# A change to a kernel

A Trainium2 kernel in Tile. Each change is traced through the code before it is run; then its result is given, and at the end why.

## The inputs

From the reference program:

~~~python
D_MODEL = 1024
BATCH = 1
SEQ = 1024
DEPTH = 1
DEC_BATCH = 8
DEC_SEQ = 16
PAST_LEN = 256
CHUNK = 64
EPS = 1e-6
CONV_W = 4
A_WIDTH = D_MODEL // 4
B_WIDTH = D_MODEL // 2
C_WIDTH = D_MODEL - A_WIDTH - B_WIDTH
A_HEADS = 4
A_HEAD_DIM = A_WIDTH // A_HEADS
LRU_C = 8.0
B_HEAD_DIM = 64
B_HEADS = B_WIDTH // B_HEAD_DIM
B_GROUPS = 2
B_HPG = B_HEADS // B_GROUPS
B_STATE = 128
B_CONV_DIM = B_WIDTH + 2 * B_GROUPS * B_STATE
C_HEADS = 4
C_KDIM = C_WIDTH // C_HEADS
C_VDIM = C_WIDTH // C_HEADS
D_FF = ((-(-8 * D_MODEL // 3)) + 255) // 256 * 256
SPLIT_SIZES = (A_WIDTH, A_WIDTH, B_WIDTH, B_CONV_DIM, B_HEADS, C_WIDTH, C_WIDTH, C_WIDTH, C_WIDTH)
SPLIT_IDX = tuple(int(v) for v in np.cumsum(SPLIT_SIZES)[:-1])
IN_COLS = sum(SPLIT_SIZES)
kernel_name = "hymba_rglru_ssd_hgrn2_stream_step"
~~~

The reference program's inputs, by name, type and shape:

~~~text
x_prompt: float32 [1, 1024, 1024]
x_sample: float32 [8, 16, 1024]
state_rglru_conv: float32 [1, 8, 3, 256]
state_rglru_h: float32 [1, 8, 256]
state_ssd_conv: float32 [1, 8, 3, 1024]
state_ssd: float32 [1, 8, 8, 64, 128]
state_hgrn: float32 [1, 8, 4, 64, 64]
norm1_w: float32 [1, 1024]
w_in: float32 [1, 1024, 3080]
rglru_conv_w: float32 [1, 4, 256]
rglru_conv_b: float32 [1, 256]
rglru_wa: float32 [1, 4, 64, 64]
rglru_ba: float32 [1, 256]
rglru_wx: float32 [1, 4, 64, 64]
rglru_bx: float32 [1, 256]
rglru_lambda: float32 [1, 256]
ssd_conv_w: float32 [1, 4, 1024]
ssd_conv_b: float32 [1, 1024]
ssd_dt_bias: float32 [1, 8]
ssd_a_log: float32 [1, 8]
ssd_d: float32 [1, 8]
ssd_norm_w: float32 [1, 512]
hgrn_lb: float32 [1, 256]
hgrn_norm_w: float32 [1, 256]
w_out: float32 [1, 1024, 1024]
norm2_w: float32 [1, 1024]
w_ffn_gate: float32 [1, 1024, 2816]
w_ffn_up: float32 [1, 1024, 2816]
w_ffn_down: float32 [1, 2816, 1024]
final_norm_w: float32 [1024]
~~~

## The kernel

This version passes the check below. Parts that the changes do not touch are left out, as marked.

~~~python
from contextlib import ExitStack
import numpy as np
import concourse.bass as bass
import concourse.tile as tile
from concourse import mybir
from concourse import bacc as _bacc
from concourse._compat import with_exitstack
from concourse.bass_utils import run_bass_kernel_spmd
F32 = mybir.dt.float32
F32R = mybir.dt.float32r
BF16 = mybir.dt.bfloat16
U8 = mybir.dt.uint8
AF = mybir.ActivationFunctionType
ALU = mybir.AluOpType
P = 128
D = 1024
KD = 8
NCHUNK = 3
TPC = 3
CH = TPC * P
NT = NCHUNK * TPC
NTOK = NT * P
NB = 8
DS = 16
DFF = 2816
NF = DFF // P
EPS = 1e-6
NLEV = 7
CORR = [1.0, 1.0 / 3, 1.0 / 5, 1.0 / 7, 1.0 / 9, 1.0 / 11, 1.0 / 13, 1.0 / 15]
V_N1, V_N2, V_CWA, V_CBA, V_BA, V_BX, V_LAM, V_CWB, V_CBB, V_FN = 0, 8, 16, 24, 26, 28, 30, 32, 64, 72
NV = 80
M_UP, M_US, M_BONE, M_SEQ, M_HS, M_RS = 0, 128, 256, 384, 392, 394
NM = 522
POS = [3, 0, 1, 2, 4, 5, 6, 7, 8]
TCARGS = dict(schedule_with_timeline_sim=True)
MPR = 2000
SB = 6
XB = 2
FM = 3
PB = dict(a=2, b=2, c=3, d=1)
TQ = 1
SQ = 1
PRI = 3000
WV = 4
# ... lines 45 to 61 left out
    return np.concatenate([np.eye(P, dtype=np.float32), np.ones((P, P), np.float32), m], 1), lev
@with_exitstack
def hybrid_step(ctx, tc, xT, xTp, vec, rows, nrow, wch, wtk0, wtk1, wout, wgate, wup, wdown,
# ... lines 65 to 67 left out
    V, S, G, T = nc.vector, nc.scalar, nc.gpsimd, nc.tensor
    dma = nc.sync.dma_start
    cp = ctx.enter_context(tc.tile_pool(name="cp", bufs=1))
    xp = ctx.enter_context(tc.tile_pool(name="xp", bufs=1))
    wp = ctx.enter_context(tc.tile_pool(name="wp", bufs=3))
    io = ctx.enter_context(tc.tile_pool(name="io", bufs=1))
    ps = ctx.enter_context(tc.tile_pool(name="ps", bufs=1, space=bass.MemoryType.PSUM))
    dp = ctx.enter_context(tc.tile_pool(name="dp", bufs=1, space=bass.MemoryType.DRAM))
    ffd = dp.tile([NF // 2, P, 7 * NTOK // 2], F32, tag="ffd", name="ffd")
    x1d = dp.tile([P, KD, NTOK], F32, tag="x1d", name="x1d")
    xbcd = dp.tile([NT, P, 8 * P], F32, tag="xbcd", name="xbcd")
    zd = dp.tile([NT, P, 512], F32, tag="zd", name="zd")
    vod = dp.tile([NT, P, 512], F32, tag="vod", name="vod")
    qkbd = dp.tile([NT, P, 6 * P], F32, tag="qkbd", name="qkbd")
    mixd = dp.tile([NCHUNK, P, 2, KD, CH], F32, tag="mixd", name="mixd")
    ad = dp.tile([72, P], F32, tag="acd", name="acd")
    p1 = tc.tile_pool(name="p1", bufs=1)
    cio = cp.tile([P, 2 * P], F32, name="cio")
    vc = cp.tile([P, NV], F32, name="vc")
    cst = cp.tile([P, 4], F32, name="cst")
# ... lines 88 to 90 left out
    ident, ones = cio[:, 0:P], cio[:, P:2 * P]
# ... lines 92 to 94 left out
    rstd1 = cp.tile([P, NT], F32, name="rstd1")
    rrow = cp.tile([P, NTOK], F32, name="rrow")
    def bank(tag, name, shape):
        n = int(np.prod(shape))
        t = ps.tile([P, 512], F32, tag=tag, name=name, bufs=PB[tag])
        v = t[:, 0:n]
        if len(shape) == 2:
            v = v.rearrange("p (a b) -> p a b", b=shape[1])
        elif len(shape) == 3:
            v = v.rearrange("p (a b c) -> p a b c", b=shape[1], c=shape[2])
        return v
    def mm(out, lhsT, rhs, start=True, stop=True):
        T.matmul(out, lhsT, rhs, start=start, stop=stop)
    def mm3(out, a, b, start, stop):
        (ah, al), (bh, bl) = a, b
        T.matmul(out, ah, bh, start=start, stop=False)
        T.matmul(out, ah, bl, start=False, stop=False)
        T.matmul(out, al, bh, start=False, stop=stop)
    def feed():
        return tc.high_priority(offset=PRI)
    wcount, pcount, bcount = [0], [0, 0], [0]
    def load_w(src, n, name, spare=False):
        raw = wp.tile([P, 1056], F32, tag="wraw", name=f"wr_{name}", bufs=2)
        if spare:
            hi, lo = [pg.tile([P, 1024], F32R, tag=t, name=f"wx_{t}") for t in ("s1p", "g1")]
        else:
            hi = wp.tile([P, 1056], F32R, tag="whi", name=f"wh_{name}")
            lo = wp.tile([P, 1056], F32R, tag="wlo", name=f"wl_{name}")
# ... lines 123 to 129 left out
    def wk(w, k, n):
        return w[0][:, k * n:(k + 1) * n], w[1][:, k * n:(k + 1) * n]
    def powc(out, x, c):
        n = x.shape[1]
        G.tensor_tensor(out, x, cst[:, c:c + 1].to_broadcast([P, n]), ALU.pow)
    def rstd_from(out, ss, n):
        V.tensor_scalar(out, ss, 1.0 / n, EPS, ALU.mult, ALU.add)
        powc(out, out, 0)
    def split(dst_hi, dst_lo, src, eng):
        S.activation(dst_hi, src, AF.Copy)
        eng.tensor_tensor(dst_lo, src, dst_hi.bitcast(F32), ALU.subtract)
    pr = p1.__enter__()
    cm = pr.tile([P, NM], F32, name="cm")
    lev = pr.tile([P, NLEV, 64], U8, name="lev")
    rw = pr.tile([P, 24], F32, name="rw")
    nwr = pr.tile([P, 768], F32, name="nwr")
    wbd = pr.tile([P, 4, P], F32, name="wbd")
# ... lines 147 to 149 left out
    st = {}
    def load_cm():
        if "cm" not in st:
            st["cm"] = dma(cio, cmat[:, 0:2 * P])
    def row_scale(rs, sq, c, name):
        load_cm()
        pc = bank("d", f"pss{name}", [TPC])
# ... lines 157 to 160 left out
        dg = io.tile([P, CH], F32, tag="tq", name=f"dg{name}", bufs=TQ)
        for i in range(TPC):
            V.tensor_scalar(dg[:, i * P:(i + 1) * P], ident, rs[:, i:i + 1], None, ALU.mult)
        pb = bank("d", f"prr{name}", [CH])
        mm(pb, ones, dg)
        V.tensor_copy(rrow[:, c * CH:(c + 1) * CH], pb)
    def add_sq(sq, x, k, name, eng):
        if k == 0:
            S.activation(sq, x, AF.Square)
        else:
            tq = io.tile([P, CH], F32, tag="tq", name=f"tq{name}_{k}", bufs=TQ)
            S.activation(tq, x, AF.Square)
            eng.tensor_tensor(sq, sq, tq, ALU.add)
    def slot(c, name, dt=F32R):
        return xp.tile([P, 2, KD, CH], dt, tag=f"hT{c}", name=name)
    def norm1(c):
# ... lines 177 to 179 left out
        for k in range(0, KD, 3):
            n = min(3, KD - k)
            x = pr.tile([P, 3, CH], F32, tag="S", name=f"xk{c}_{k}", bufs=SB)
# ... lines 183 to 195 left out
    def ch_tile(m, name):
        w = st.pop(("w", name), None) or load_w(wch[m], 1024, name)
        for c in range(NCHUNK):
            hT = st["hT", c]
            tg = "a"
            if name[0] in "fq":
                tg = "aabbccc"[pcount[0] % 7]
                pcount[0] += 1
            pm = bank(tg, f"pm{name}_{c}", [CH])
            for k in range(KD):
                mm3(pm, wk(w, k, P), (hT[:, 0, k, :], hT[:, 1, k, :]), k == 0, k == KD - 1)
            yield c, pm
    def tok_piece(w, n, name, ts=range(NT)):
        for t in ts:
            hT, i = st["hT", t // TPC], t % TPC
            pm = bank("a", f"pt{name}_{t}", [n])
            for k in range(KD):
                mm3(pm, (hT[:, 0, k, i * P:(i + 1) * P], hT[:, 1, k, i * P:(i + 1) * P]),
                    wk(w[k // 4], k % 4, n), k == 0, k == KD - 1)
            yield t, pm
    def stile(name, dt=F32):
        return pr.tile([P, NTOK], dt, tag="S", name=name, bufs=SB)
    def plain_tile(m, name):
        out = stile(name)
        for c, pm in ch_tile(m, name):
            cs = slice(c * CH, (c + 1) * CH)
            with feed():
                V.tensor_tensor(out[:, cs], pm, rrow[:, cs], ALU.mult)
        return out
    def conv_tile(m, q, cw, cb, name):
        out = stile(name)
        raw = pr.tile([P, NB * 19 + 3 + 1024], F32, tag="raw", name=f"raw{name}")
        rs = raw[:, 0:NB * 19].rearrange("p (b s) -> p b s", s=19)
# ... lines 229 to 231 left out
        for c, pm in ch_tile(m, name):
# ... lines 233 to 249 left out
    def mix_a(j):
# ... lines 251 to 261 left out
        S.activation(t4, t1, AF.Exp, bias=sp2[:, 2 + j:3 + j], scale=sp2[:, 2 + j:3 + j])
        S.activation(t1, t1, AF.Tanh, bias=sp2[:, j:j + 1], scale=sp2[:, j:j + 1])
# ... lines 264 to 271 left out
        sm = pr.tile([P, NB], F32, tag="sm", name=f"sm{j}")
# ... lines 273 to 285 left out
        S.activation(t4, t4, AF.Tanh, scale=float(np.sqrt(2.0 / np.pi)))
# ... lines 287 to 293 left out
    def to_tiles(dst, src):
        dma(dst.rearrange("t p s -> p t s"), src.rearrange("p (t s) -> p t s", s=P))
# ... lines 296 to 298 left out
        S.activation(ct, f, AF.Tanh, scale=0.5)
        S.activation(ct, ct, AF.Abs)
        S.activation(ct, ct, AF.Ln, bias=cst[:, 1:2], scale=0.5)
# ... lines 302 to 309 left out
    def proj_q(j):
        q = plain_tile(12 + j, f"q{j}")
        S.activation(q, q, AF.Silu)
        to_tiles(qkbd[:, :, j * P:(j + 1) * P], q)
    def proj_vdt():
        w = [load_w(wtk0[h], 1056, f"t0{h}") for h in range(2)]
        for t, pm in tok_piece(w, 264, "v"):
            r = rstd1[:, t:t + 1]
            sg = pr.tile([P, 256], F32, tag="stg", name=f"vs{t}", bufs=2)
            with feed():
                V.scalar_tensor_tensor(dtr[:, t * 8:t * 8 + 8], pm[:, 0:8], r, dtb, ALU.mult, ALU.add)
                S.activation(sg, pm[:, 8:264], AF.Copy, scale=r)
                dma(vod[t, :, 0:256], sg)
    def proj_gate(w, name, dst, ts=range(NT)):
        for t, pm in tok_piece(w, 256, name, ts):
            sg = pr.tile([P, 256], F32, tag="stg", name=f"gs{name}{t}", bufs=2)
            th = pr.tile([P, 256], F32, tag="th", name=f"th{name}{t}", bufs=2)
            with feed():
                S.activation(sg, pm, AF.Copy, scale=rstd1[:, t:t + 1])
                S.activation(th, sg, AF.Tanh, scale=0.5)
                V.scalar_tensor_tensor(sg, th, 1.0, sg, ALU.add, ALU.mult)
                dma(dst[t], sg)
    def proj_og():
        w = [load_w(wtk1[2, h], 1024, f"t3{h}") for h in range(2)]
        proj_gate(w, "og", vod[:, :, 256:512])
    def proj_z():
        for c in range(NCHUNK):
            for g in range(2):
                w = [load_w(wtk1[g, h], 1024, f"t1{g}{h}{c}") for h in range(2)]
                proj_gate(w, f"z{g}", zd[:, :, g * 256:g * 256 + 256], range(c * TPC, (c + 1) * TPC))
    def proj_xbc():
        for m in range(8):
            x = conv_tile(4 + m, 2 + m, [vc[:, V_CWB + j * 8 + m:V_CWB + j * 8 + m + 1] for j in range(4)],
                          vc[:, V_CBB + m:V_CBB + m + 1], f"b{m}")
            with feed():
                S.activation(x, x, AF.Silu)
            to_tiles(xbcd[:, :, m * P:(m + 1) * P], x)
    def halves(ap, m):
        v = ap.rearrange("p j (b two m) -> p (j b) two m", two=2, m=m)
        return v[:, :, 0, :], v[:, :, 1, :]
    def mix_c(t):
        samp, first = t == 0, t == 1
        qkb = pr.tile([P, 6, P], F32, tag="ld1", name=f"qkb{t}", bufs=2)
        dma(qkb.rearrange("p a s -> p (a s)"), qkbd[t])
        vo = pr.tile([P, 512], F32, tag="ld2", name=f"vo{t}", bufs=2)
# ... lines 355 to 359 left out
        for lg in range(l0, NLEV, 2):
            ls = range(lg, min(lg + 2, NLEV))
            W = pr.tile([P, 2, 2, P], F32, tag="W", name=f"W{t}_{lg}", bufs=2)
# ... lines 363 to 370 left out
            Q = qbd[(lg // 2) % 2]
# ... lines 372 to 387 left out
        qe = pr.tile([P, 2, P], F32, tag="qe", name=f"qe{t}")
        ke = pr.tile([P, 2, P], F32, tag="ke", name=f"ke{t}")
# ... lines 390 to 393 left out
        d0 = pr.tile([P, 4], F32, tag="d0", name=f"d0{t}")
# ... lines 395 to 397 left out
        ebl = pr.tile([P, 2, nb], F32, tag="ebl", name=f"ebl{t}")
        bv = bt.rearrange("p j (b s) -> p (j b) s", s=w)
# ... lines 400 to 405 left out
        qx = pr.tile([P, 2, P], F32, tag="qx", name=f"qx{t}")
# ... lines 407 to 411 left out
        kt = pr.tile([P, 256], F32, tag="kt", name=f"kt{t}")
        S.activation(kt, pk.rearrange("p a b -> p (a b)"), AF.Copy)
        po = [bank("c", f"po{t}_{r}", [2, 64]) for r in range(2)]
        if samp:
            sc0 = pr.tile([P, 2, NB, 64], F32, tag="S", name="sc0", bufs=SB)
# ... lines 417 to 430 left out
        if samp:
            V.tensor_tensor(sc0.rearrange("p j b v -> p (j b) v"), sc0.rearrange("p j b v -> p (j b) v"),
                            ebl.rearrange("p j b -> p (j b)").unsqueeze(2).to_broadcast([P, 16, 64]), ALU.mult)
            for j in range(2):
                pn = bank("c", f"pnc{j}", [NB, 64])
                for hh in range(2):
                    h = 2 * j + hh
                    for b in range(0, NB, 4):
                        vm = pr.tile([P, 4, 64], F32, tag="th", name=f"vm{h}{b}", bufs=2)
# ... lines 440 to 455 left out
        o = pr.tile([P, 4, 64], F32, tag="oc", name=f"oc{t}")
# ... lines 457 to 461 left out
        ss = pr.tile([P, 1], F32, tag="ssc", name=f"ssc{t}", bufs=2)
# ... lines 463 to 466 left out
        pm = bank("d", f"pmc{t}", [2, P])
        for j in range(2):
            T.transpose(pm[:, j, :], of[:, j * P:(j + 1) * P], ident)
        mo = pr.tile([P, 2, 2, P], F32R, tag="mo", name=f"mo{t}")
# ... lines 471 to 491 left out
    NH = 8 * NT
    def ssd_steps():
# ... lines 494 to 497 left out
        pb = bank("d", "pacs", [2, NH])
# ... lines 499 to 509 left out
        at = pr.tile([NH, P], F32, tag="sm2", name="acT")
        V.tensor_copy(at, pt[0:NH, :])
        dma(ad, at)
        dab = pr.tile([P, NB, 8], F32, tag="oc", name="dab")
# ... lines 514 to 518 left out
    def mix_b(t, last):
        samp, first = t == 0, t == 1
# ... lines 521 to 523 left out
        cs = slice(i * P, (i + 1) * P)
        bcount[0] += 1
        if bcount[0] % 2:
            wk6 = [pr.tile([P, 1024], F32, tag="S", name=f"wb{t}_{j}", bufs=SB) for j in range(6)]
# ... lines 528 to 534 left out
        for g in range(2):
            L = wk6[2][:, g * 512:g * 512 + 512].rearrange("p (h s) -> p h s", s=P)
# ... lines 537 to 554 left out
        for g in range(2):
            L = Lg[g]
# ... lines 557 to 566 left out
        if samp:
            for b in range(NB):
# ... lines 569 to 575 left out
                bm = pr.tile([P, 2, P], F32, tag="ke", name=f"bm{b}")
# ... lines 577 to 596 left out
        py = bank("c", f"py{t}", [8, 64])
        for h in range(8):
            mm(py[:, h, :], Lg[h // 4][:, h % 4, :], xd[:, h, :])
        if not first:
            for g in range(2):
                V.tensor_tensor(xq[:, g * 4:g * 4 + 4, :], pis[g].rearrange("p (h d) -> p h d", d=64),
                                ex[:, t * 8 + g * 4:t * 8 + g * 4 + 4].unsqueeze(2).to_broadcast([P, 4, 64]),
                                ALU.mult)
            G.tensor_tensor(yv, yv, xq, ALU.add)
# ... lines 606 to 608 left out
        ss = pr.tile([P, 2], F32, tag="ssb", name=f"ssb{t}", bufs=2)
        jk = xq.rearrange("p h d -> p (h d)")
        for g in range(2):
            S.activation(jk[:, g * 256:g * 256 + 256], yf[:, g * 256:g * 256 + 256], AF.Square,
                         accum_out=ss[:, g:g + 1])
        rstd_from(ss, ss, 256)
        for g in range(2):
            V.scalar_tensor_tensor(yf[:, g * 256:g * 256 + 256], yf[:, g * 256:g * 256 + 256], ss[:, g:g + 1],
                                   nwr[:, g * 256:g * 256 + 256], ALU.mult, ALU.mult)
        pm = bank("d", f"pmb{t}", [4, P])
        for k in range(4):
            T.transpose(pm[:, k, :], yf[:, k * P:(k + 1) * P], ident)
        if last:
            mT = st["mT", c]
            split(mT[:, 0, 2:6, cs], mT[:, 1, 2:6, cs], pm, V)
        else:
            mo = wk6[5].bitcast(F32R).rearrange("p (a k s) -> p a k s", a=2, s=P)
            split(mo[:, 0], mo[:, 1], pm, V)
            for hl in range(2):
                dma(mixd[c, :, hl, 2:6, cs], mo[:, hl].bitcast(F32))
        if t == NT - 1:
            dma(o_psb, Sb)
    def mixt(c):
        mT = slot(2 - c, f"mT{c}")
        st["mT", c] = mT
        for hl in range(2):
            for ks in ((0, 2), (6, 8)):
                G.dma_start(mT[:, hl, ks[0]:ks[1], :], mixd[c, :, hl, ks[0]:ks[1], :])
        for hl in range(2):
            G.dma_start(mT[:, hl, 2:6, 0:2 * P], mixd[c, :, hl, 2:6, 0:2 * P])
    def w_out(c):
        mT = st["mT", c]
        cs = slice(c * CH, (c + 1) * CH)
        sq = io.tile([P, CH], F32, tag="sq", name=f"sq2{c}", bufs=SQ)
        for m in range(KD):
            if m % 3 == 0:
                xg = io.tile([P, 1280], F32, tag="xTin", name=f"xr{c}_{m}", bufs=XB)
                n = min(3, KD - m)
                dma(xg[:, 0:n * CH], xTp[c, :, m * CH:(m + n) * CH])
            xr = xg[:, m % 3 * CH:(m % 3 + 1) * CH]
            w = load_w(wout[m], 1024, f"o{m}{c}")
            pm = bank("a", f"pw{c}_{m}", [CH])
            for k in range(KD):
                mm3(pm, wk(w, k, P), (mT[:, 0, k, :], mT[:, 1, k, :]), k == 0, k == KD - 1)
            with feed():
                V.tensor_tensor(xr, xr, pm, ALU.add)
                dma(x1d[:, m, cs], xr)
                add_sq(sq, xr, m, f"2{c}", V)
        r = io.tile([P, TPC], F32, tag="r2", name=f"r2_{c}", bufs=2)
        row_scale(r, [sq], c, f"2{c}")
    with feed():
        dma(vc, vec)
        st["w", "f0"] = load_w(wch[14], 1024, "f0")
        norm1(0)
    dma(cm, cmat[:, 2 * P:])
    levf = pr.tile([P, NLEV, 64], F32, tag="raw", name="levf")
    dma(levf, clev)
    V.tensor_copy(lev, levf)
    dma(rw, rows.to_broadcast([P, 24]))
    dma(nwr, nrow.to_broadcast([P, 768]))
    G.memset(wbd, 0.0)
    for hh in range(2):
        dma(wbd[hh * 64:hh * 64 + 64, :, hh * 64:hh * 64 + 64], wabd[hh * 64:hh * 64 + 64])
    cvs = pr.tile([P, 10, NB, 3], F32, name="cvs")
    dma(cvs[:, 0:2], sca)
    dma(cvs[:, 2:10], scb)
    cvp = pr.tile([P, 10, 3], F32, name="cvp")
    h0t = pr.tile([P, 2, NB], F32, name="h0t")
    dma(h0t, h0)
    hca = pr.tile([P, 2], F32, name="hca")
    hb = cp.tile([P, 4], F32, name="hb")
    V.tensor_scalar(hb, vc[:, V_BA:V_BA + 4], 0.5, None, ALU.mult)
    spt = pr.tile([P, 4 * NH], F32, name="spt")
    nl = cp.tile([P, 4], F32, name="nl")
    V.tensor_scalar(nl[:, 0:2], vc[:, V_LAM:V_LAM + 2], -1.0, None, ALU.mult)
    softplus(nl[:, 2:4], nl[:, 0:2], spt, 2)
    sp2 = cp.tile([P, 4], F32, name="sp2")
    V.tensor_scalar(sp2[:, 0:2], nl[:, 2:4], 2.0, None, ALU.mult)
    V.tensor_scalar(sp2[:, 2:4], nl[:, 2:4], -4.0, None, ALU.mult)
    arow = cp.tile([P, 8], F32, name="arow")
    G.tensor_tensor(arow, cst[:, 2:3].to_broadcast([P, 8]), rw[:, 8:16], ALU.pow)
    V.tensor_scalar(arow, arow, -1.0, None, ALU.mult)
    Sb = pr.tile([P, 512], F32, name="Sb")
    Sc = pr.tile([P, 2, 64], F32, name="Sc")
    att_c = [pr.tile([P, 4, P], F32, name=f"attc{j}") for j in range(2)]
    for a in att_c:
        G.memset(a, 0.0)
    qbd = [pr.tile([P, 2, 2, 2, 64], F32, name=f"qbd{j}") for j in range(2)]
    for a in qbd:
        G.memset(a, 0.0)
    zw = [pr.tile([P, 2, 240], F32, name=f"zw{j}") for j in range(2)]
    for a in zw:
        G.memset(a, 0.0)
    dtr = pr.tile([P, NH], F32, name="dtr")
    sml = pr.tile([P, 6, NH], F32, name="sml")
    etb = pr.tile([P, NB, 8], F32, name="etb")
    with feed():
        norm1(1)
        norm1(2)
# ... lines 708 to 726 left out
    st["ws"] = xp.tile([P, 6, 1024], F32, tag="hT0", name="ws")
    st["s0f"] = xp.tile([P, NB, 512], F32, tag="hT1", name="s0f")
    dma(st["s0f"], s0b)
    for c in range(NCHUNK):
        ts = [POS.index(c * TPC + i) for i in range(TPC)]
        for t in ts:
            if t == ts[-1]:
                mixt(c)
            with tc.high_priority(offset=MPR):
                mix_b(t, t == ts[-1])
        if c == 1:
# ... lines 738 to 740 left out
    pg = ctx.enter_context(tc.tile_pool(name="p2", bufs=1))
    BN, BO = (256, 320), (0, 512)
    B0 = [pg.tile([P, 2, 7, 256], F32R, tag=f"b0_{k}", name=f"b0_{k}") for k in range(4)]
    B1 = []
    B11, B21, B22, T1, T4, T2, T3 = range(7)
    def b_part(s, k, hl, lo, n):
        if s == 0:
            return B0[k][:, hl, lo:lo + n, :]
        u = k * 2 + hl
        if lo < 3:
            t, o = (0, u * 3) if u < 5 else (1, 0) if u == 5 else (2, (u - 6) * 3)
        else:
            t, o = (0, 15) if u == 0 else (1, 3 + (u - 1) * 4) if u < 5 else (2, 6 + (u - 5) * 4)
        o += lo - (3 if lo >= 3 else 0)
        return B1[t][:, o * 320:(o + n) * 320].rearrange("p (j s) -> p j s", s=320)
    def build(s):
        n, o = BN[s], BO[s]
        if s == 0:
            x0 = xp.tile([P, 4, 4, 256], F32, tag="hT2", name="x0")
        else:
            B1.extend(xp.tile([P, 19 * 320], F32R, tag=f"hT{j}", name=f"b1_{j}") for j in range(3))
        for k in range(4):
            if s == 0:
                t = x0[:, k]
            else:
                t = (pg if k % 3 == 0 else io).tile([P, 1280], F32, tag=("xb", "xTin", "xTin")[k % 3], name=f"xb{k}",
                                                    bufs=(1, XB, XB)[k % 3])
                t = t.rearrange("p (j s) -> p j s", s=n)
            for j, kk, h in ((0, k, 0), (1, k + 4, 0), (2, k + 4, 1), (3, k, 1)):
                dma(t[:, j, :], x1d[:, kk, o + h * n:o + h * n + n])
                V.scalar_tensor_tensor(t[:, j, :], t[:, j, :], n2[:, kk:kk + 1], rrow[:, o + h * n:o + h * n + n],
                                       ALU.mult, ALU.mult)
            split(b_part(s, k, 0, 0, 3), b_part(s, k, 1, 0, 3), t[:, 0:3, :], V if s else G)
            for d, x, z in ((0, 3, 0), (3, 2, 3), (2, 2, 0), (1, 1, 2)):
                V.tensor_tensor(t[:, d, :], t[:, x, :], t[:, z, :], ALU.subtract)
            split(b_part(s, k, 0, 3, 4), b_part(s, k, 1, 3, 4), t, V)
    def a_parts(w, pair, name, single):
        def pairs(src, nm, eng=G):
            hi = wp.tile([P, 1056], F32R, tag="whi", name=f"ah_{nm}")[:, 0:1024]
            lo = wp.tile([P, 1056], F32R, tag="wlo", name=f"al_{nm}")[:, 0:1024]
            split(hi, lo, src, eng)
            return hi, lo
        with feed():
            ra, rb = [wp.tile([P, 1056], F32, tag="wraw", name=f"wr_{name}{j}", bufs=2)[:, 0:1024] for j in range(2)]
            for j, r in enumerate((ra, rb)):
                dma(r, w[2 * pair + j])
            s1 = pg.tile([P, 512], F32, tag="s1", name=f"s1_{name}")
            s1p = pg.tile([P, 2, 512], F32R, tag="s1p", name=f"s1p_{name}")
            g0 = pairs(ra, f"{name}0")
            V.tensor_tensor(s1, rb[:, 0:512], rb[:, 512:1024], ALU.add)
            V.tensor_tensor(rb[:, 0:512], ra[:, 0:512], rb[:, 0:512], ALU.subtract)
            V.tensor_tensor(ra[:, 0:512], s1, ra[:, 0:512], ALU.subtract)
            V.tensor_tensor(ra[:, 512:1024], ra[:, 512:1024], ra[:, 0:512], ALU.subtract)
            g2 = pairs(ra, f"{name}2")
            g1 = pairs(rb, f"{name}1", V if single else G)
            split(s1p[:, 0, :], s1p[:, 1, :], s1, V)
        def half(g, j):
            return g[0][:, j * 512:j * 512 + 512], g[1][:, j * 512:j * 512 + 512]
        return dict(A11=half(g0, 0), A12=half(g0, 1), S1=(s1p[:, 0, :], s1p[:, 1, :]), S3=half(g1, 0),
                    A22=half(g1, 1), S2=half(g2, 0), S4=half(g2, 1))
    def gate_up(pair, ss, tag):
        gt = {s: pg.tile([P, 2, 2, BN[s]], F32, tag=f"g{s}", name=f"g{s}_{tag}") for s in ss}
        for w, up in ((wgate, False), (wup, True)):
            nm = f"{'gu'[up]}{tag}"
            tm = {}
            for s in ss:
                tm[s] = [pg.tile([P, BN[s]], F32, tag=f"pt{s}{j}", name=f"pt{s}{j}_{nm}") for j in range(3)]
            A = a_parts(w, pair, nm, len(ss) == 1)
            def prod(a, b, s):
                pm = bank("abcabcdc"[pcount[0] % 8], f"p{a}{s}_{nm}", [BN[s]])
                pcount[0] += 1
                for k in range(4):
                    ks = slice(k * P, (k + 1) * P)
                    mm3(pm, (A[a][0][:, ks], A[a][1][:, ks]),
                        (b_part(s, k, 0, b, 1)[:, 0, :], b_part(s, k, 1, b, 1)[:, 0, :]), k == 0, k == 3)
                return pm
            def out(s, i, h, x, pm):
                g, u = gt[s][:, i, h, :], tm[s][0]
                if up:
                    V.tensor_tensor(u, x, pm, ALU.add)
                    G.tensor_tensor(g, g, u, ALU.mult)
                else:
                    V.tensor_tensor(g, x, pm, ALU.add)
                    S.activation(g, g, AF.Silu)
            for sp in ((1,), (0,)) if up and pair == NF // 2 - 1 else (ss,):
                for s in sp:
                    S.activation(tm[s][0], prod("A11", B11, s), AF.Copy)
                for s in sp:
                    V.tensor_tensor(tm[s][1], tm[s][0], prod("S2", T2, s), ALU.add)
                for s in sp:
                    out(s, 0, 0, tm[s][0], prod("A12", B21, s))
                for s in sp:
                    V.tensor_tensor(tm[s][2], tm[s][1], prod("S3", T3, s), ALU.add)
                for s in sp:
                    pm = prod("S1", T1, s)
                    V.tensor_tensor(tm[s][1], tm[s][1], pm, ALU.add)
                    out(s, 1, 1, tm[s][2], pm)
                for s in sp:
                    out(s, 1, 0, tm[s][2], prod("A22", T4, s))
                for s in sp:
                    out(s, 0, 1, tm[s][1], prod("S4", B22, s))
        for s in ss:
            n, o = BN[s], 7 * BO[s] // 2
            b11, b12, b21, b22 = [gt[s][:, i, h, :] for i in range(2) for h in range(2)]
            t1, t2, t3 = tm[s]
            V.tensor_tensor(t1, b12, b11, ALU.subtract)
            V.tensor_tensor(t3, b22, b12, ALU.subtract)
            V.tensor_tensor(t2, b22, t1, ALU.subtract)
            V.tensor_tensor(b12, b21, t2, ALU.subtract)
            dma(ffd[pair, :, o:o + 4 * n], gt[s].rearrange("p i h s -> p (i h s)"))
            for j in range(3):
                dma(ffd[pair, :, o + (4 + j) * n:o + (5 + j) * n], tm[s][j])
    w_out(2)
    build(0)
    gate_up(0, (0,), "0a")
    build(1)
    gate_up(0, (1,), "0b")
    for pair in range(1, NF // 2):
        gate_up(pair, (0, 1), str(pair))
    E = [xp.tile([P, 6144], F32R, tag=f"hT{j}", name=f"e{j}") for j in range(3)]
    AS = [pg.tile([P, 3584], F32R, tag=f"b0_{k}", name=f"as{k}") for k in range(4)]
    GRP = [(0,)] + [(f, f + 1) for f in range(1, NF // 2, 2)]
    D11, DT4, D21, D22, DT1, DT2, DT3 = range(7)
    A11, A12, A22, S2, S4, S1, S3 = range(7)
    def a_view(g, mp):
        nf = len(GRP[g])
        if g == 0:
            v = (E[2][:, 3584:5376], AS[3][:, 0:1792], AS[3][:, 1792:3584], AS[2][:, 0:1792])[mp]
        else:
            v = AS[mp]
        return v.rearrange("p (a f o s) -> p a f o s", a=2, f=nf, s=P)
    def b_part2(s, j, q, m):
        n = BN[s]
        if s == 1 or j == 0:
            v = E[j if s else 2][:, 0:14 * n].rearrange("p (a o s) -> p a o s", a=2, s=n)
            return v[:, 0, q:q + m], [(q, v[:, 1, q:q + m])]
        hi = E[2][:, 3584:5376].rearrange("p (o s) -> p o s", s=n)
        l0 = E[1][:, 4480:6016].rearrange("p (o s) -> p o s", s=n)
        l1 = E[2][:, 5376:5632].rearrange("p (o s) -> p o s", s=n)
        e = min(q + m, 6)
        return hi[:, q:q + m], ([(q, l0[:, q:e])] if q < 6 else []) + ([(6, l1)] if q + m == 7 else [])
    def stage(n, name):
        k = pcount[1] % 4
        pcount[1] += 1
        if k == 3 and n <= NTOK:
            return rrow[:, 0:n]
        if k == 1:
            return pg.tile([P, 1280], F32, tag="xb", name=name)[:, 0:n]
        return io.tile([P, 1280], F32, tag="xTin", name=name, bufs=XB)[:, 0:n]
    def prep_b(g, s):
        n, o = BN[s], 7 * BO[s] // 2
        with feed():
            for j, f in enumerate(GRP[g]):
                for q, m in ((0, 4), (4, 3)):
                    t = stage(m * n, f"fr{g}{s}{j}{q}")
                    dma(t, ffd[f, :, o + q * n:o + (q + m) * n])
                    t = t.rearrange("p (o s) -> p o s", s=n)
                    hi, ls = b_part2(s, j, q, m)
                    S.activation(hi, t, AF.Copy)
                    for q2, lo in ls:
                        m2 = lo.shape[1]
                        (G if q else V).tensor_tensor(
                            lo, t[:, q2 - q:q2 - q + m2], hi[:, q2 - q:q2 - q + m2].bitcast(F32), ALU.subtract)
    def prep_a(g, mp):
        fs = GRP[g]
        t = stage(512 * len(fs), f"wd{g}_{mp}")
        v = a_view(g, mp)
        with feed():
            dma(t, wdown[mp, :, fs[0] * 512:(fs[0] + len(fs)) * 512])
            t = t.rearrange("p (f q s) -> p f q s", q=4, s=P)
            split(v[:, 0, :, 0:3], v[:, 1, :, 0:3], t[:, :, 0:3], V)
            V.tensor_tensor(t[:, :, 2], t[:, :, 3], t[:, :, 2], ALU.add)
            V.tensor_tensor(t[:, :, 3], t[:, :, 0], t[:, :, 3], ALU.subtract)
            V.tensor_tensor(t[:, :, 0], t[:, :, 2], t[:, :, 0], ALU.subtract)
            V.tensor_tensor(t[:, :, 1], t[:, :, 1], t[:, :, 0], ALU.subtract)
            split(v[:, 0, :, 3:7], v[:, 1, :, 3:7], t, G)
    acc = {}
    def acc_slots():
        u = {0: [], 1: []}
        for tag, n in (("whi", 3), ("wlo", 3), ("wraw", 2)):
            for j in range(n):
                t = wp.tile([P, 1056], F32, tag=tag, name=f"ac_{tag}{j}", **(dict(bufs=2) if tag == "wraw" else {}))
                u[1] += [t[:, i * 320:(i + 1) * 320] for i in range(3)]
        for tag, w, n in (("s1", 512, 2), ("s1p", 1024, 4), ("g0", 1024, 4), ("g1", 1280, 5),
                          ("pt00", 256, 1), ("pt01", 256, 1), ("pt02", 256, 1), ("pt10", 320, 1), ("pt11", 320, 1),
                          ("pt12", 320, 1), ("tq", CH, 1), ("sq", CH, 1), ("ac", 256, 1)):
            t = (io if tag in ("tq", "sq") else pg).tile([P, w], F32, tag=tag, name=f"ac_{tag}")
            u[0] += [t[:, i * 256:(i + 1) * 256] for i in range(n)]
        for s in range(2):
            for mp in range(4):
                for a in range(6):
                    acc[s, mp, a] = u[s][mp * 6 + a]
    C11, U2, W7, Y5, C12, C21 = range(6)
    def products(g, s, mp):
        nf = len(GRP[g])
        first, final = g == 0, g == len(GRP) - 1
        av = a_view(g, mp)
        bv = []
        for j in range(nf):
            bv.append([(x[:, 0], ls[0][1][:, 0]) for x, ls in (b_part2(s, j, b, 1) for b in range(7))])
        c11, u2, w7, y5, c12, c21 = [acc[s, mp, a] for a in range(6)]
        def prod(a, b):
            pm = bank("abcabcdc"[pcount[0] % 8], f"pd{g}_{s}{mp}{a}", [BN[s]])
            pcount[0] += 1
            for j in range(nf):
                mm3(pm, (av[:, 0, j, a], av[:, 1, j, a]), bv[j][b], j == 0, j == nf - 1)
            return pm
        def add(x, pm, new=None):
            with feed():
                if first and new is not None:
                    if new is S:
                        S.activation(x, pm, AF.Copy)
                    else:
                        V.tensor_copy(x, pm)
                else:
                    V.tensor_tensor(x, x, pm, ALU.add)
        pm = prod(A11, D11)
        add(c11, pm, S)
        add(u2, pm, V)
        add(u2, prod(S2, DT2))
        add(w7, prod(S3, DT3), S)
        if final:
            with feed():
                V.tensor_tensor(w7, w7, u2, ALU.add)
                G.tensor_tensor(c21, c21, w7, ALU.add)
        add(y5, prod(S1, DT1), S)
        if final:
            with feed():
                V.tensor_tensor(w7, w7, y5, ALU.add)
                V.tensor_tensor(y5, y5, u2, ALU.add)
                V.tensor_tensor(c12, c12, y5, ALU.add)
        add(c12, prod(S4, D22), V)
        add(c21, prod(A22, DT4), V)
        add(c11, prod(A12, D21))
    def residual(s, mp):
        n = BN[s]
        xr = stage(4 * n, f"xr3{s}{mp}")
        dma(xr.rearrange("p (i s) -> p i s", i=2), x1d[:, 2 * mp:2 * mp + 2, BO[s]:BO[s] + 2 * n])
        x11, x12, x21, x22 = [xr[:, i * n:(i + 1) * n] for i in range(4)]
        G.tensor_tensor(x21, x21, x22, ALU.subtract)
        for a, x in ((C11, x11), (C12, x12), (C21, x21), (W7, x22)):
            G.tensor_tensor(acc[s, mp, a], acc[s, mp, a], x, ALU.add)
    def final_out(s, mp, i, h):
        return acc[s, mp, ((C11, C12), (C21, W7))[i][h]]
    def squares(s, mp):
        n = BN[s]
        if mp == 0:
            st["sq"] = pg.tile([P, 1280], F32, tag="xb", name=f"t3{s}")
        with feed():
            for h in (1, 0):
                for i in range(2):
                    x = final_out(s, mp, i, h)
                    sq = acc[s, 0, (U2, Y5)[h]]
                    if mp == 0 and i == 0:
                        S.activation(sq, x, AF.Square)
                    else:
                        k = h * 2 + i
                        t = st["sq"][:, k * n:(k + 1) * n]
                        S.activation(t, x, AF.Square)
                        (V if (s == 0 and mp == 3 and h == 0) else G).tensor_tensor(sq, sq, t, ALU.add)
                    S.activation(x, x, AF.Copy, scale=fn[:, 2 * mp + i:2 * mp + i + 1])
    def stats(s, h):
        n = BN[s]
        sq = acc[s, 0, (U2, Y5)[h]]
        parts = [(o, min(P, n - o)) for o in range(0, n, P)]
        pc = bank("d", f"pf{s}{h}", [len(parts)])
        rs = io.tile([P, len(parts)], F32, tag="r2", name=f"r3{s}{h}", bufs=2)
        dg = io.tile([P, 1280], F32, tag="xTin", name=f"dg{s}{h}", bufs=XB)[:, 0:n]
        for i, (o, w) in enumerate(parts):
            mm(pc[0:w, i:i + 1], sq[:, o:o + w], ones[:, 0:1])
        for w, a, b in ((P, 0, n // P),) + (((64, n // P, n // P + 1),) if n % P else ()):
            V.tensor_scalar(rs[0:w, a:b], pc[0:w, a:b], 1.0 / D, EPS, ALU.mult, ALU.add)
            G.tensor_tensor(rs[0:w, a:b], rs[0:w, a:b], cst[0:w, 0:1].to_broadcast([w, b - a]), ALU.pow)
        for i, (o, w) in enumerate(parts):
            V.tensor_scalar(dg[0:w, o:o + w], ident[0:w, 0:w], rs[0:w, i:i + 1], None, ALU.mult)
        pb = bank("d", f"pr{s}{h}", [n])
        for i, (o, w) in enumerate(parts):
            mm(pb[:, o:o + w], ones[0:w, :], dg[0:w, o:o + w])
        cs = slice(BO[s] + h * n, BO[s] + h * n + n)
        V.tensor_copy(rrow[:, cs], pb)
    def scale_out(s, h):
        n = BN[s]
        cs = slice(BO[s] + h * n, BO[s] + h * n + n)
        for m in range(KD):
            x = final_out(s, m // 2, m % 2, h)
            (G if m % 3 == 1 or s and m % 2 else V).tensor_tensor(x, x, rrow[:, cs], ALU.mult)
            dma(y[:, m, cs], x)
    prep_b(0, 1)
    for mp in range(4):
        prep_a(0, mp)
    acc_slots()
    prep_b(0, 0)
    for g in range(len(GRP)):
        final = g == len(GRP) - 1
        for s in (1, 0):
            for mp in range(4):
                products(g, s, mp)
                if final:
                    squares(s, mp)
                    if s == 0 and mp < 3:
                        for f in (lambda: (stats(1, 1), stats(1, 0)), lambda: scale_out(1, 1), lambda: scale_out(1, 0))[mp:mp + 1]:
                            f()
                elif s == 0:
                    for q in ((0, 1, (), (2, 3)) if g == 0 else range(4))[mp:mp + 1]:
                        for x in np.atleast_1d(q):
                            prep_a(g + 1, int(x))
            if 0 < g < len(GRP) - 1:
                residual(s, g - 1)
            if not final:
                prep_b(g + 1, s)
    for h in (1, 0):
        with feed():
            stats(0, h)
            scale_out(0, h)
def _lay(i):
    a = {k: np.ascontiguousarray(np.asarray(v)) for k, v in i.items()}
    cc = np.concatenate
    def vecs(*xs):
        return cc([np.asarray(x).reshape(-1, P) for x in xs], 0).T
    xs = a["x_sample"].reshape(1, P, D)
    xtok = cc([xs, a["x_prompt"].reshape(8, P, D)], 0)
    xT, xTp = [v.reshape(NCHUNK, CH, KD, P).transpose(0, 3, 2, 1).reshape(NCHUNK, P, KD * CH)
               for v in (xtok, xtok[np.argsort(POS)])]
    w = a["w_in"][0]
    def cht(w, c0, n):
        return w[:, c0:c0 + n].reshape(KD, P, n // P, P).transpose(2, 1, 0, 3).reshape(n // P, P, KD * P)
    def tok(w):
        n = w.shape[1]
        return w.reshape(2, 4, P, n).transpose(0, 2, 1, 3).reshape(2, P, 4 * n)
    wch = cc([cht(w, 0, 512), cht(w, 1024, 1024), cht(w, 2056, 512)], 0)
    wtk0 = tok(cc([w[:, 2048:2056], w[:, 2568:2824]], 1))
    wtk1 = np.stack([tok(w[:, 512:768]), tok(w[:, 768:1024]), tok(w[:, 2824:3080])])
    wo = a["w_out"][0]
    wout = cht(wo, 0, D)
    vec = vecs(a["norm1_w"], a["norm2_w"], a["rglru_conv_w"], a["rglru_conv_b"], a["rglru_ba"], a["rglru_bx"],
               a["rglru_lambda"], a["ssd_conv_w"], a["ssd_conv_b"], a["final_norm_w"])
    rows = cc([a["ssd_dt_bias"], a["ssd_a_log"], a["ssd_d"]], 1)
    nrow = cc([a["ssd_norm_w"], a["hgrn_norm_w"]], 1)
    wabd = np.stack([a["rglru_wa"][0].reshape(2, P, 64), a["rglru_wx"][0].reshape(2, P, 64)])
    wabd = wabd.reshape(4, P, 64).transpose(1, 0, 2)
    sca = a["state_rglru_conv"][0].reshape(NB, 3, 2, P).transpose(3, 2, 0, 1)
    scb = a["state_ssd_conv"][0].reshape(NB, 3, 8, P).transpose(3, 2, 0, 1)
    h0 = a["state_rglru_h"][0].reshape(NB, 2, P).transpose(2, 1, 0)
    s0b = a["state_ssd"][0].reshape(NB, 512, P).transpose(2, 0, 1)
    s0c = a["state_hgrn"][0].reshape(NB, 2, P, 64).transpose(2, 1, 0, 3)
    wd = a["w_ffn_down"][0].reshape(NF // 2, 2, P, 4, 2, P).transpose(3, 2, 0, 4, 1, 5)
    wd = wd.reshape(4, P, NF // 2, 4, P)[:, :, :, [0, 1, 3, 2]].reshape(4, P, NF // 2 * 512)
    cmat, clev = _consts()
    return [xT, xTp, vec, rows, nrow, wch, wtk0, wtk1, wout,
            cht(a["w_ffn_gate"][0], 0, DFF), cht(a["w_ffn_up"][0], 0, DFF), wd,
            wabd, sca, scb, h0, s0b, s0c, cmat, clev]
_OUTS = [(P, KD, NTOK), (P, 2, 3), (P, 2), (P, 8, 3), (P, 512), (P, 2, 64),
         (P, 2, NB, 3), (P, 2, NB), (P, 8, NB, 3), (P, NB, 512), (P, 2, NB, 64)]
def _unlay(o):
    yy, pca, ph, pcb, psb, psc, sca, sh, scb, ssb, ssc = o
    yy = yy.transpose(2, 1, 0).reshape(NT, P, D)[POS].reshape(NTOK, D)
    return (yy[P:].reshape(1, 1024, D), yy[:P].reshape(NB, DS, D),
            pca.transpose(2, 1, 0).reshape(1, 1, 3, 256), ph.T.reshape(1, 1, 256),
            pcb.transpose(2, 1, 0).reshape(1, 1, 3, 1024), psb.T.reshape(1, 1, 8, 64, 128),
            psc.transpose(1, 0, 2).reshape(1, 1, 4, 64, 64),
            sca.transpose(2, 3, 1, 0).reshape(1, NB, 3, 256), sh.transpose(2, 1, 0).reshape(1, NB, 256),
            scb.transpose(2, 3, 1, 0).reshape(1, NB, 3, 1024),
            ssb.transpose(1, 2, 0).reshape(1, NB, 8, 64, 128),
            ssc.transpose(2, 1, 0, 3).reshape(1, NB, 4, 64, 64))
def kernel(**inputs):
    arrays = [np.ascontiguousarray(x) for x in _lay(inputs)]
    nc = _bacc.Bacc("TRN2", target_bir_lowering=False, num_devices=1)
    feed, aps = {}, []
    for j, x in enumerate(arrays):
        name = f"in_{j}_dram"
        feed[name] = x
        aps.append(nc.dram_tensor(name, x.shape, mybir.dt.from_np(x.dtype), kind="ExternalInput").ap())
    outs = []
    for j, s in enumerate(_OUTS):
        outs.append(nc.dram_tensor(f"out_{j}_dram", s, F32, kind="ExternalOutput").ap())
    with tile.TileContext(nc, **TCARGS) as tc:
        hybrid_step(tc, *aps, *outs)
    r = run_bass_kernel_spmd(nc, [feed], core_ids=[0]).results[0]
    return tuple(np.ascontiguousarray(v) for v in _unlay([np.asarray(r[f"out_{j}_dram"]) for j in range(len(_OUTS))]))
~~~

## The check

Each version is built for the chip and then run in the instruction-level simulator with its race detector on. The run must end, and the outputs must be finite and agree with the reference within bounds. A version can fail by a data race, a semaphore race, a deadlock, NaN or inf, wrong values, a read of memory that it has not written, or a refusal by the build. The simulator fills memory that was never written with NaN and refuses most reads of bytes that still belong to an earlier tile. Tile gives a tile its slot at its first write; tiles of one tag take their slots in the order in which the code first writes them, while other ready work may be reordered; a deadlock over slots is found when the kernel is built.

## Change 1, to the kernel above

~~~diff
--- before.py
+++ after.py
@@ -841,6 +841,9 @@
                     out(s, 0, 1, tm[s][1], prod("S4", B22, s))
         for s in ss:
             n, o = BN[s], 7 * BO[s] // 2
+            if pair == 0:
+                dma(ffd[pair, :, o:o + 4 * n], gt[s].rearrange("p i h s -> p (i h s)"))
+                continue
             b11, b12, b21, b22 = [gt[s][:, i, h, :] for i in range(2) for h in range(2)]
             t1, t2, t3 = tm[s]
             V.tensor_tensor(t1, b12, b11, ALU.subtract)
@@ -859,16 +862,11 @@
         gate_up(pair, (0, 1), str(pair))
     E = [xp.tile([P, 6144], F32R, tag=f"hT{j}", name=f"e{j}") for j in range(3)]
     AS = [pg.tile([P, 3584], F32R, tag=f"b0_{k}", name=f"as{k}") for k in range(4)]
-    GRP = [(0,)] + [(f, f + 1) for f in range(1, NF // 2, 2)]
+    NG = NF // 4 + 1
     D11, DT4, D21, D22, DT1, DT2, DT3 = range(7)
     A11, A12, A22, S2, S4, S1, S3 = range(7)
-    def a_view(g, mp):
-        nf = len(GRP[g])
-        if g == 0:
-            v = (E[2][:, 3584:5376], AS[3][:, 0:1792], AS[3][:, 1792:3584], AS[2][:, 0:1792])[mp]
-        else:
-            v = AS[mp]
-        return v.rearrange("p (a f o s) -> p a f o s", a=2, f=nf, s=P)
+    def a_view(mp):
+        return AS[mp].rearrange("p (a f o s) -> p a f o s", a=2, f=2, s=P)
     def b_part2(s, j, q, m):
         n = BN[s]
         if s == 1 or j == 0:
@@ -890,7 +888,7 @@
     def prep_b(g, s):
         n, o = BN[s], 7 * BO[s] // 2
         with feed():
-            for j, f in enumerate(GRP[g]):
+            for j, f in enumerate((2 * g - 1, 2 * g)):
                 for q, m in ((0, 4), (4, 3)):
                     t = stage(m * n, f"fr{g}{s}{j}{q}")
                     dma(t, ffd[f, :, o + q * n:o + (q + m) * n])
@@ -902,11 +900,10 @@
                         (G if q else V).tensor_tensor(
                             lo, t[:, q2 - q:q2 - q + m2], hi[:, q2 - q:q2 - q + m2].bitcast(F32), ALU.subtract)
     def prep_a(g, mp):
-        fs = GRP[g]
-        t = stage(512 * len(fs), f"wd{g}_{mp}")
-        v = a_view(g, mp)
+        t = stage(1024, f"wd{g}_{mp}")
+        v = a_view(mp)
         with feed():
-            dma(t, wdown[mp, :, fs[0] * 512:(fs[0] + len(fs)) * 512])
+            dma(t, wdown[mp, :, (2 * g - 1) * 512:(2 * g + 1) * 512])
             t = t.rearrange("p (f q s) -> p f q s", q=4, s=P)
             split(v[:, 0, :, 0:3], v[:, 1, :, 0:3], t[:, :, 0:3], V)
             V.tensor_tensor(t[:, :, 2], t[:, :, 3], t[:, :, 2], ALU.add)
@@ -931,19 +928,50 @@
                 for a in range(6):
                     acc[s, mp, a] = u[s][mp * 6 + a]
     C11, U2, W7, Y5, C12, C21 = range(6)
+    A0 = E[2][:, 2048:6144].rearrange("p (m a q s) -> p m a q s", m=4, a=2, s=P)
+    def b0_view(s):
+        n = BN[s]
+        return E[2 if s == 0 else 0][:, 0:8 * n].rearrange("p (a q s) -> p a q s", a=2, s=n)
+    def prep0_b(s):
+        n, o = BN[s], 7 * BO[s] // 2
+        v = b0_view(s)
+        with feed():
+            t = stage(4 * n, f"fr0{s}")
+            dma(t, ffd[0, :, o:o + 4 * n])
+            split(v[:, 0], v[:, 1], t.rearrange("p (q s) -> p q s", s=n), V)
+    def prep0_a(j):
+        with feed():
+            t = stage(1024, f"wd0_{j}")
+            for i in range(2):
+                dma(t[:, i * 512:(i + 1) * 512], wdown[2 * j + i, :, 0:512])
+            v = A0[:, 2 * j:2 * j + 2]
+            split(v[:, :, 0], v[:, :, 1], t.rearrange("p (m q s) -> p m q s", m=2, s=P), (V, G)[j])
+    def products0(s, mp):
+        bv = b0_view(s)
+        for i, h, a in ((0, 0, C11), (1, 1, W7), (0, 1, C12), (1, 0, C21)):
+            pm = bank("abcabcdc"[pcount[0] % 8], f"pd0_{s}{mp}{a}", [BN[s]])
+            pcount[0] += 1
+            for k in range(2):
+                q = ((0, 1), (3, 2))[i][k]
+                mm3(pm, (A0[:, mp, 0, q], A0[:, mp, 1, q]), (bv[:, 0, 2 * k + h], bv[:, 1, 2 * k + h]), k == 0, k == 1)
+            x = acc[s, mp, a]
+            with feed():
+                if a == C21:
+                    V.tensor_tensor(x, pm, acc[s, mp, W7], ALU.subtract)
+                else:
+                    S.activation(x, pm, AF.Copy)
     def products(g, s, mp):
-        nf = len(GRP[g])
-        first, final = g == 0, g == len(GRP) - 1
-        av = a_view(g, mp)
+        first, final = g == 1, g == NG - 1
+        av = a_view(mp)
         bv = []
-        for j in range(nf):
+        for j in range(2):
             bv.append([(x[:, 0], ls[0][1][:, 0]) for x, ls in (b_part2(s, j, b, 1) for b in range(7))])
         c11, u2, w7, y5, c12, c21 = [acc[s, mp, a] for a in range(6)]
         def prod(a, b):
             pm = bank("abcabcdc"[pcount[0] % 8], f"pd{g}_{s}{mp}{a}", [BN[s]])
             pcount[0] += 1
-            for j in range(nf):
-                mm3(pm, (av[:, 0, j, a], av[:, 1, j, a]), bv[j][b], j == 0, j == nf - 1)
+            for j in range(2):
+                mm3(pm, (av[:, 0, j, a], av[:, 1, j, a]), bv[j][b], j == 0, j == 1)
             return pm
         def add(x, pm, new=None):
             with feed():
@@ -955,10 +983,10 @@
                 else:
                     V.tensor_tensor(x, x, pm, ALU.add)
         pm = prod(A11, D11)
-        add(c11, pm, S)
+        add(c11, pm)
         add(u2, pm, V)
         add(u2, prod(S2, DT2))
-        add(w7, prod(S3, DT3), S)
+        add(w7, prod(S3, DT3))
         if final:
             with feed():
                 V.tensor_tensor(w7, w7, u2, ALU.add)
@@ -969,8 +997,8 @@
                 V.tensor_tensor(w7, w7, y5, ALU.add)
                 V.tensor_tensor(y5, y5, u2, ALU.add)
                 V.tensor_tensor(c12, c12, y5, ALU.add)
-        add(c12, prod(S4, D22), V)
-        add(c21, prod(A22, DT4), V)
+        add(c12, prod(S4, D22))
+        add(c21, prod(A22, DT4))
         add(c11, prod(A12, D21))
     def residual(s, mp):
         n = BN[s]
@@ -991,33 +1019,41 @@
                 for i in range(2):
                     x = final_out(s, mp, i, h)
                     sq = acc[s, 0, (U2, Y5)[h]]
-                    if mp == 0 and i == 0:
-                        S.activation(sq, x, AF.Square)
-                    else:
-                        k = h * 2 + i
-                        t = st["sq"][:, k * n:(k + 1) * n]
-                        S.activation(t, x, AF.Square)
-                        (V if (s == 0 and mp == 3 and h == 0) else G).tensor_tensor(sq, sq, t, ALU.add)
+                    k = h * 2 + i
+                    t = sq if mp == 0 and i == 0 else st["sq"][:, k * n:(k + 1) * n]
+                    S.activation(t, x, AF.Square)
+                    if mp < 3 and (mp or i):
+                        G.tensor_tensor(sq, sq, t, ALU.add)
                     S.activation(x, x, AF.Copy, scale=fn[:, 2 * mp + i:2 * mp + i + 1])
-    def stats(s, h):
+    def stats(s):
         n = BN[s]
-        sq = acc[s, 0, (U2, Y5)[h]]
-        parts = [(o, min(P, n - o)) for o in range(0, n, P)]
-        pc = bank("d", f"pf{s}{h}", [len(parts)])
-        rs = io.tile([P, len(parts)], F32, tag="r2", name=f"r3{s}{h}", bufs=2)
-        dg = io.tile([P, 1280], F32, tag="xTin", name=f"dg{s}{h}", bufs=XB)[:, 0:n]
-        for i, (o, w) in enumerate(parts):
-            mm(pc[0:w, i:i + 1], sq[:, o:o + w], ones[:, 0:1])
-        for w, a, b in ((P, 0, n // P),) + (((64, n // P, n // P + 1),) if n % P else ()):
-            V.tensor_scalar(rs[0:w, a:b], pc[0:w, a:b], 1.0 / D, EPS, ALU.mult, ALU.add)
-            G.tensor_tensor(rs[0:w, a:b], rs[0:w, a:b], cst[0:w, 0:1].to_broadcast([w, b - a]), ALU.pow)
-        for i, (o, w) in enumerate(parts):
+        dg = io.tile([P, 1280], F32, tag="xTin", name=f"dg{s}", bufs=XB)[:, 0:2 * n]
+        parts = [(h, o, min(P, n - o)) for h in range(2) for o in range(0, n, P)]
+        parts = sorted(parts, key=lambda p: -p[2])
+        pc = bank("d", f"pf{s}", [len(parts)])
+        rs = io.tile([P, len(parts)], F32, tag="r2", name=f"r3{s}", bufs=2)
+        for i, (h, o, w) in enumerate(parts):
+            sq = [acc[s, 0, (U2, Y5)[h]]] + [st["sq"][:, k * n:(k + 1) * n] for k in (2 * h, 2 * h + 1)]
+            for j, x in enumerate(sq):
+                mm(pc[0:w, i:i + 1], x[:, o:o + w], ones[:, 0:1], j == 0, j == 2)
+        nf = sum(p[2] == P for p in parts)
+        for w, a, b in ((P, 0, nf), (64, nf, len(parts))):
+            if a < b:
+                V.tensor_scalar(rs[0:w, a:b], pc[0:w, a:b], 1.0 / D, EPS, ALU.mult, ALU.add)
+                G.tensor_tensor(rs[0:w, a:b], rs[0:w, a:b], cst[0:w, 0:1].to_broadcast([w, b - a]), ALU.pow)
+        for i, (h, o, w) in enumerate(parts):
+            o += h * n
             V.tensor_scalar(dg[0:w, o:o + w], ident[0:w, 0:w], rs[0:w, i:i + 1], None, ALU.mult)
-        pb = bank("d", f"pr{s}{h}", [n])
-        for i, (o, w) in enumerate(parts):
-            mm(pb[:, o:o + w], ones[0:w, :], dg[0:w, o:o + w])
-        cs = slice(BO[s] + h * n, BO[s] + h * n + n)
-        V.tensor_copy(rrow[:, cs], pb)
+        for h in range(2):
+            pb = bank("d", f"pr{s}{h}", [n])
+            for i, (hh, o, w) in enumerate(parts):
+                if hh == h:
+                    mm(pb[:, o:o + w], ones[0:w, :], dg[0:w, h * n + o:h * n + o + w])
+            cs = slice(BO[s] + h * n, BO[s] + h * n + n)
+            if h:
+                S.activation(rrow[:, cs], pb, AF.Copy)
+            else:
+                V.tensor_copy(rrow[:, cs], pb)
     def scale_out(s, h):
         n = BN[s]
         cs = slice(BO[s] + h * n, BO[s] + h * n + n)
@@ -1025,33 +1061,38 @@
             x = final_out(s, m // 2, m % 2, h)
             (G if m % 3 == 1 or s and m % 2 else V).tensor_tensor(x, x, rrow[:, cs], ALU.mult)
             dma(y[:, m, cs], x)
-    prep_b(0, 1)
-    for mp in range(4):
-        prep_a(0, mp)
+    prep0_b(1)
+    for j in range(2):
+        prep0_a(j)
     acc_slots()
-    prep_b(0, 0)
-    for g in range(len(GRP)):
-        final = g == len(GRP) - 1
+    prep0_b(0)
+    for g in range(NG):
+        final = g == NG - 1
         for s in (1, 0):
             for mp in range(4):
+                if g == 0:
+                    products0(s, mp)
+                    if s == 1:
+                        prep_a(1, mp)
+                    continue
                 products(g, s, mp)
                 if final:
                     squares(s, mp)
-                    if s == 0 and mp < 3:
-                        for f in (lambda: (stats(1, 1), stats(1, 0)), lambda: scale_out(1, 1), lambda: scale_out(1, 0))[mp:mp + 1]:
-                            f()
+                    if s == 0 and mp == 0:
+                        with feed():
+                            stats(1)
+                    elif s == 0 and mp < 3:
+                        scale_out(1, 2 - mp)
                 elif s == 0:
-                    for q in ((0, 1, (), (2, 3)) if g == 0 else range(4))[mp:mp + 1]:
-                        for x in np.atleast_1d(q):
-                            prep_a(g + 1, int(x))
-            if 0 < g < len(GRP) - 1:
+                    prep_a(g + 1, mp)
+            if 0 < g < NG - 1:
                 residual(s, g - 1)
             if not final:
                 prep_b(g + 1, s)
-    for h in (1, 0):
-        with feed():
-            stats(0, h)
-            scale_out(0, h)
+    with feed():
+        stats(0)
+        scale_out(0, 1)
+        scale_out(0, 0)
 def _lay(i):
     a = {k: np.ascontiguousarray(np.asarray(v)) for k, v in i.items()}
     cc = np.concatenate
~~~

### Trace

**Step 1. The hunks in order.**
- `gate_up`: for `pair == 0` the four quadrants in `gt[s]` go to `ffd[0, :, o:o+4n]` raw, then `continue`.
- `GRP` becomes `NG`; `a_view(mp)` always uses `AS[mp]`.
- `prep_b` and `prep_a` take f-pairs `(2g-1, 2g)`.
- New `A0`, `b0_view`, `prep0_b`, `prep0_a`, `products0` use parts of `E[0]` and `E[2]`, staging tiles and banks a to d.
- `products`: `first` is now g == 1, and C11, W7, C12, C21 always add.
- `squares`: the mp == 3 squares are no longer added into `sq`; they stay in `st["sq"]`.
- `stats(s)` covers both halves and sums three matmuls per part; it uses tags `xTin`, `r2` and bank d.
- Driver loop: new prologue, group 0 by `products0`, `stats(1)` called at s == 0, mp == 0.

**Step 2. Do the group counts agree?** `NF` is 22, so `NG = 22 // 4 + 1` is 6. The old `GRP` held (0,), (1,2), (3,4), (5,6), (7,8), (9,10), also six. For g = 1 the new pair is (1,2), and for g = 5 it is (9,10). `residual` runs for g = 1..4 with mp 0..3. All eleven pairs are covered once.

**Step 3. Does the plain product for pair 0 index the right quadrants?** `gt` is rearranged `p (i h s)`, so quadrant 2*i+h holds FFN half i and token half h. `products0` reads `2 * k + h`, with k the contraction half. In `_lay` the weight quadrants are (out, k) in order 0,1,2,3, then `[0, 1, 3, 2]`. Stored positions are therefore (0,0), (0,1), (1,1), (1,0). The table `((0, 1), (3, 2))[i][k]` picks 0,1 for output half 0 and 3,2 for output half 1. This matches.

**Step 4. Is the seed of the accumulators consistent with the last combination?** At the end `w7 += u2`, `c21 += w7`, then `w7 += y5`. A seed in W7 thus also flows into C21. `products0` seeds W7 second and C21 last, with `V.tensor_tensor(x, pm, acc[s, mp, W7], ALU.subtract)`. The extra W7 cancels. U2 and Y5 get no seed and are first written at g == 1 by `add(u2, pm, V)` and `add(y5, prod(S1, DT1), S)`, before their adds. The subtraction has one PSUM input, which is legal on VectorE.

**Step 5. Sizes and reuse of E.** `A0` is 4*2*4*128 = 4096 columns, 2048 to 6144 of `E[2]`. `b0_view(0)` is 8*256 = 2048 columns, 0 to 2048 of `E[2]`; `b0_view(1)` is 2560 columns of `E[0]`. They are disjoint. `prep_b(1, 1)` overwrites `E[0]` and `E[1]` after `products0(1, *)`; the `continue` leaves only the mp loop. `prep_b(1, 0)` overwrites `E[2]` after `products0(0, *)`. These are same-tile accesses that Tile orders. `prep_a(1, mp)` writes `AS[mp]`, which is not `A0`. No overlap in the wrong order.

**Step 6. Staging.** `stage` calls in the prologue: 1280 with k = 0 (`xTin`), 1024 with k = 1 (`xb`), 1024 with k = 2 (`xTin`), 1024 with k = 3 (`rrow`, 1152 wide). `prep0_a` fills both halves of `t` by two DMAs before the split; the view m=2, q=4, s=128 is 1024 columns. Every byte is written first.

**Step 7. `stats` shapes.** For s = 1, n = 320: widths 128, 128, 64 for each half, sorted as four full parts and two of 64. `nf` is 4, so `rs[:, 0:4]` and `rs[0:64, 4:6]` are written. `dg` uses 640 of 1280 columns. For s = 0 there are four parts, and `if a < b` skips the second. Each column of `pc` is a group completed before the next starts. The Trainium skill's PSUM page says `first_mm` clears bits and not data, so finished columns keep their sums. The layout is sound.

**Step 8. Which tile does `stats(1)` read through `st["sq"]`?** The reads are `st["sq"][:, k * n:(k + 1) * n] for k in (2 * h, 2 * h + 1)`. They are meant to be the mp == 3 squares of s = 1. Followed by hand at g = 5:
- s = 1, mp = 0: `squares` runs `st["sq"] = pg.tile([P, 1280], F32, tag="xb", name=f"t3{s}")`, tile `t31`.
- s = 1, mp = 1..3: `t31` is reused; after mp = 3 its 0 to 1280 hold the four squares of 320 columns.
- s = 0, mp = 0: `products(5, 0, 0)`, then `squares(0, 0)`. The condition `if mp == 0` holds again, so `st["sq"]` is replaced by `t30`.
- Only then `if s == 0 and mp == 0: ... stats(1)`.

So `stats(1)` looks up the key after it was rebound. The list is built inside `stats`, at call time; no earlier reference to `t31` is kept. It reads `t30`.

**Step 9. What of `t30` is written by then?** In `squares(0, 0)`, n = 256, and for i == 0 `t` is `sq`, the accumulator. Only i == 1 writes `t30`: k = 3 gives columns 768 to 1024, and k = 1 gives 256 to 512. `stats(1)` reads, for n = 320, h = 0: columns 0 to 320 and 320 to 640; h = 1: 640 to 960 and 960 to 1280. The first matmul on `st["sq"]` (i = 0, j = 1) reads columns 0 to 128, which no instruction of `t30` has written. Columns 512 to 768 and 1024 to 1280 are likewise unwritten; k = 0 and k = 2 are first written at mp = 1, later in the code, and 1024 to 1280 never.

**Step 10. Could those bytes pass as the right data?** Tag `xb` has one slot, so `t30` takes the bytes of `t31`, and the old squares of s = 1 lie there physically in part. They belong to an earlier tile, and the check refuses such a read. `feed()` only changes priority; it cannot bind the read to `t31`. Even without that refusal, columns 256 to 512 and 768 to 1024 would hold squares of s = 0, so the sums would be wrong.

**Step 11. Remaining places.** `stats(0)` at the end reads `t30` after mp = 3 has filled all four 256-column pieces; it is sound. The slot order on `xb` (prep stages, `t31`, `t30`) has each earlier tile's last use before the next first write, so no slot cycle shows in the printed lines. GpSimd takes no PSUM operand in the new code.

**Step 12. Forecast.** The Strassen removal for pair 0 closes in every index checked. The fault is the rebinding of `st["sq"]` before `stats(1)`: its matmul reads unwritten columns of `t30` on every schedule. The read should be refused as another tile's bytes, ahead of any comparison of values.

Verdict before the run: it reads memory that it has not written, or goes out of bounds (chance of passing: 3 in 100).

### Result

The version failed with a data race.

~~~text
RaceCondition: Single-core race (core 0)
READ(t30_14521) without proper synchronization with prior op WRITE(t31_14230) which is Activation instruction #769, but this READ is only synchronized with Activation instructions through #763.
Prior Instruction I-14455 : ACT Activation wait:S[DVE_49]>=1955 out=[dt.float32@t31_14230_set:[[1280, 128], [1, 320]]] in=[dt.float32@ac_wraw0_11662_set:[[1056, 128], [1, 320]], 0, 1, 0] func=ActivationFunctionType.Square  update:S[Activation_49]++1
Current Instruction I-14536 :  PE Matmult out=[dt.float32@pf1_14533_set:[[512, 128], [1, 1]]] in=[dt.float32@cio_80_set+128:[[256, 128], [1, 1]], dt.float32@t30_14521_set:[[1280, 128], [1, 128]]] start_tensor_calc=False stop_tensor_calc=False tile_size=(128, 128) tile_position=(0, 0) 
~~~

## Trying a fix

Steps 8 to 10 found it: the PE `Matmult` into `pf1` reads `t30` at columns 0 to 128, over `t31`'s Activation square #769, while synchronized only through #763. `stats(1)` must read `t31` before `squares(0, 0)` rebinds it; with one `xb` slot, a second key would not suffice.

~~~diff
--- before.py
+++ after.py
@@ -1078,9 +1078,9 @@
                 products(g, s, mp)
                 if final:
-                    squares(s, mp)
                     if s == 0 and mp == 0:
                         with feed():
                             stats(1)
-                    elif s == 0 and mp < 3:
+                    squares(s, mp)
+                    if s == 0 and 0 < mp < 3:
                         scale_out(1, 2 - mp)
                 elif s == 0:
~~~

`stats(1)` now finds `t31` with all four 320-column squares written, and `t30` takes the `xb` slot only after those reads. `scale_out(1, 1)` and `scale_out(1, 0)` stay at mp 1 and 2. No tile or bank is added; the tag `d` order of `pf1`, `pr10` and `pr11` remains sequential. The remaining risk is a value fault in the pair 0 path that the race stopped short of showing, but its indices and seeds close by hand. Chance of passing: 90 in 100.

The patched version passed the check.

The run confirms the order of the calls, and with it the rest of change 1, including the pair 0 path, passes the check; the patched version was not run on a chip. The patch cures the fault. It gives up no part of the change: with one `xb` slot, `t30`'s first write has to follow the reads of `t31` anyway. Calling `stats(1)` right after the s = 1 pass is another place to mend. The try's clause that a second key would not suffice is not shown by any run: a key that kept `t31` would name the right tile, and `t30`'s first write would then have to wait for those reads.

## Why change 1 failed

The deciding rule comes from the message: a read must be synchronized with the prior write of its bytes. Tile orders accesses of one tile, and the columns read had no writer in the new tile. Before the change `stats` read only the accumulators in `acc[s, 0, ...]`, which are kept apart by s, so rebinding `st["sq"]` could not reach it.

The result would be wrong on a chip too (not run). The Trainium skill's overview page calls unsynced concurrent access to the same memory a real hazard. Ordering alone would not help, because columns 256 to 512 would hold squares of s = 0.

The trace in hindsight. Steps 8 and 9 found the right line and even the right matmul. Step 10 went wrong in its forecast: "They belong to an earlier tile, and the check refuses such a read." It treated the old squares as already lying in the slot and did not ask what makes PE wait for the ACT writes that put them there.

`stats(1)` also sits inside `feed()`, which raises its priority. Step 10 noted that priority only as unable to rebind the name, and step 12 carried the refusal into the forecast. The race detector was part of the stated check, and an unordered pair on the same bytes was the finding to rank first.

The pass of the patched version bears out the trace's view that the pair 0 path, the group counts and the `stats` layout are sound. The trace named no second fault, and none showed.

To carry over. When a call that reads a tile through a dictionary key comes after code that rebinds the key, check which tile it gets, whether the call was moved or only its reads are new. If it reads columns of the new tile that have no writer, ask what orders that read behind the earlier tile's writes before forecasting a refused read.
